# A change to a kernel

A Trainium2 kernel in raw Bass. Each change is traced through the code before it is run; then its result is given, and at the end why.

## The inputs

From the reference program:

~~~python
D_MODEL = 1024
BATCH = 1
SEQ = 512
DEPTH = 2
N_MIXERS = 2
EPS = 1e-6
NEG_INF = -1e30
HG_HEADS = 8
HG_DK = 128
HG_DV = D_MODEL // HG_HEADS
HG_CHUNK = 64
NSA_HEADS = 16
NSA_KV = 4
NSA_GROUP = NSA_HEADS // NSA_KV
NSA_HD = D_MODEL // NSA_HEADS
CMP_LEN = 32
CMP_STRIDE = 16
SEL_LEN = 64
SEL_TOPK = 16
WINDOW = 512
Q_BLOCK = 32
FORCED_SCORE = 1e4
D_FF = 2816
CONV_W = 3
DEPTH_2 = 1
D_MIX = D_MODEL
ATT_WIDTH = D_MIX // 2
POOL_WIDTH = D_MIX - ATT_WIDTH
HEAD_DIM = 64
N_HEADS = ATT_WIDTH // HEAD_DIM
IDX_HEADS = 4
IDX_DIM = 64
IDX_ROPE_DIM = 32
INDEX_TOPK = 256
POOL_WINDOWS = (2, 4, 8, 16)
N_POOL_GROUPS = len(POOL_WINDOWS)
POOL_CH = POOL_WIDTH // N_POOL_GROUPS
ROPE_THETA = 10000.0
NORM_EPS = 1e-6
Q_BLOCK_2 = 128
IN_SPLITS = (ATT_WIDTH, ATT_WIDTH, ATT_WIDTH, IDX_HEADS * IDX_DIM, IDX_DIM, IDX_HEADS, POOL_WIDTH)
IN_COLS = sum(IN_SPLITS)
_drawn_inputs = setup_inputs
def setup_inputs(seed=0):
    out = dict(first_inputs(seed))
    for name, value in second_inputs(seed + 1).items():
        if name != "x":
            out[name + "_2"] = value
    return out
def setup_inputs(seed=0):
    import zlib
    import numpy as np
    out = dict(_drawn_inputs(seed))
    spreads = {}
    factors = {'norm_mix': 4.153,
     'norm_ffn': 4.608,
     'hg_gnorm': 6.855,
     'nsa_cmp_pe': 4.018,
     'ffn_conv_b': 6.146,
     'ffn1_norm_2': 4.722,
     'mix_norm_2': 4.058,
     'q_norm_2': 8.0,
     'k_norm_2': 8.0,
     'ffn2_norm_2': 7.487,
     'pool_scale_2': 2.713}
    for name, (base, spread) in spreads.items():
        noise = np.random.default_rng([zlib.crc32(name.encode()), seed]).standard_normal(out[name].shape)
        drawn = base * np.exp(spread * noise) if base else spread * noise
        out[name] = __import__('jax').numpy.asarray(drawn.astype(out[name].dtype))
    for name, factor in factors.items():
        out[name] = (out[name] * factor).astype(out[name].dtype)
    return out
~~~

## The kernel

This version passes the check below. Parts that the changes do not touch are left out, as marked.

~~~python
import numpy as np
import concourse.bass as bass
import concourse.mybir as mybir
F32 = mybir.dt.float32
F32R = mybir.dt.float32r
I32 = mybir.dt.int32
ALU = mybir.AluOpType
ACT = mybir.ActivationFunctionType
AX = mybir.AxisListType
P = 128
S = 512
D = 1024
KD = D // P
TT = S // P
FF = 2816
KF = FF // P
EPS = 1e-6
NEG = -1e30
RAW = 4
# ... lines 20 to 24 left out
class Engine:
    def __init__(self, prog, name, raw):
        self.prog, self.name, self.e = prog, name, raw
        self.sem = prog.nc.alloc_semaphore("done_" + name)
        self.n = 0
        self.seen = {}
    def did(self, instruction, name=None):
        instruction.then_inc(self.sem, 1)
        self.n += 1
        if name is not None:
            self.prog.events[name] = Event(self, self.n, self.prog.loop)
        return instruction
    def wait(self, *names):
        for name in names:
            self.prog.wait(self, name)
    def reach(self, sem, const, step=0):
        loop = self.prog.loop
        if loop is None or step == 0:
            if const > 0:
                self.e.wait_ge(sem, const)
        else:
            assert const > 0, const
            self.e.wait_ge(sem, loop["i"] * step + const)
            self.settle()
    def settle(self, always=False):
        if (always or self.name in ("scalar", "gpsimd")) and self.prog.loop is not None:
            self.e.sem_inc(self.prog.settled[self.name], 1)
class Program:
    def __init__(self, nc, per_loop):
# ... lines 54 to 56 left out
        self.events = {}
# ... lines 58 to 63 left out
        self.settled = {n: nc.alloc_semaphore("settled_" + n) for n in ("scalar", "gpsimd", "vector", "tensor")}
        self.engines = [self.v, self.a, self.g, self.p, self.s]
    def wait(self, eng, name):
        loop = self.loop
        ev = self.events.get(name)
        here = ev is not None and loop is not None and ev.loop is loop
        if not here:
            if ev is not None:
                const = ev.const
                if ev.loop is not None:
                    L = ev.loop
                    const += (L["count"] - 1) * L["per"][ev.eng.name]
                key = (ev.eng.name, None)
                if eng.seen.get(key, 0) < const:
                    eng.e.wait_ge(ev.eng.sem, const)
                    eng.seen[key] = const
            if loop is not None and name in loop["last"]:
                producer, k = loop["last"][name]
                src = next(x for x in self.engines if x.name == producer)
                self.wait_iter(eng, src, loop["base"][producer] + k - loop["per"][producer])
            return
        self.wait_iter(eng, ev.eng, ev.const)
# ... lines 86 to 98 left out
    def run_loop(self, name, count, body):
        base = {e.name: e.n for e in self.engines}
# ... lines 101 to 119 left out
    cols, at = [], {}
    def put(name, a):
        a = np.asarray(a, np.float32).reshape(P, -1)
        at[name] = (sum(c.shape[1] for c in cols), a.shape[1])
# ... lines 124 to 141 left out
    for tag, half in (("", 32), ("_i", 16)):
# ... lines 143 to 150 left out
class Kernel:
    def __init__(self, nc, io, const_at, per_loop):
        self.nc, self.io, self.const_at = nc, io, const_at
        self.pr = Program(nc, per_loop)
        self.v, self.a, self.g, self.p, self.s = self.pr.engines
        nc_alloc = nc.alloc_sbuf_tensor_at
        self.at = (nc.sbuf_base + 31) // 32 * 32
        self.used = 0
        def sb(name, shape, dt=F32, at=None):
            size = int(np.prod(shape[1:])) * 4
            if at is None:
                at = self.at
                self.at += (size + 31) // 32 * 32
            assert at + size <= nc.sbuf_usable_end, (name, at + size)
            return nc_alloc(name, shape, dt, offset=at)
        self.sb = sb
        width = const_at['ones'][0] + P
        self.const = sb("const", [P, width])
        self.xT = sb("xT", [P, KD, S])
        self.h_at = self.at
        self.h_hi = sb("h_hi", [P, KD, S], F32R)
        self.h_lo = sb("h_lo", [P, KD, S], F32R)
# ... lines 173 to 178 stand in the diff
        self.cvec = sb("cvec", [P, KD])
        self.vecs = sb("vecs", [P, 4, P])
        self.small = sb("small", [P, 256])
        self.scr_at = self.at
        self.arena = self.at
        self.ps = nc.alloc_psum_tensor("ps", [P, 8, S], F32)
        sem = nc.alloc_semaphore
# ... lines 186 to 196 left out
        self.M = 0
# ... lines 198 to 200 left out
    def load_const(self, dst, src):
        self.nc.scalar.dma_start(dst, src).then_inc(self.s_const, 16)
        self.n_const += 16
    def load_unit(self, halves, k=0, step=0):
        u = self.U + k
        slot = u % RAW
        assert step % RAW == 0
        self.s.reach(self.s_lo, u + 1, step)
        for dst, src in halves(self.w_raw[slot]):
            self.nc.sync.dma_start(dst, src).then_inc(self.s_raw[slot], 16)
    def split_unit(self, cols=1024, k=0, step=0, view=None):
# ... lines 212 to 221 left out
        self.nc.vector.tensor_tensor(pick(lo), pick(raw), pick(hi).bitcast(F32),
                                     ALU.subtract).then_inc(self.s_lo, 1)
# ... lines 224 to 232 left out
    def group_done(self, eng, k, step=0):
        eng.reach(self.s_mm, self.U + k + 1 + SPL, step)
    def mod_unit(self, layer, part, kt, acc, k, step=0):
        m = self.M + k
        raw = self.m_raw[m % 2]
        if m >= 2:
            self.g.reach(self.s_mac, m - 1, step)
        cols = bass.ds(part * D, D) if not isinstance(part, int) else slice(part * D, (part + 1) * D)
        self.nc.gpsimd.dma_start(raw[:, :], self.io["ada_w"][layer, kt * P:(kt + 1) * P, cols]) \
            .then_inc(self.s_m[m % 2], 16)
        self.v.reach(self.s_m[m % 2], 16 * (m // 2 + 1), 8 * step)
        if m >= 1:
            self.v.reach(self.s_mac, m, step)
        if kt == 0:
            ins = self.nc.vector.tensor_scalar(acc, raw[:, :], self.cvec[:, kt:kt + 1], None, ALU.mult)
        else:
            ins = self.nc.vector.scalar_tensor_tensor(acc, raw[:, :], self.cvec[:, kt:kt + 1], acc,
                                                      ALU.mult, ALU.add)
        ins.then_inc(self.s_mac, 1)
    def mod_finish(self, layer, part, slot, bank):
        self.p.reach(self.s_mac, self.M)
        self.p.wait(f"bank{bank}")
        for n in range(KD):
            ins = self.nc.tensor.matmul(self.ps[:, bank, n:n + 1], self.m_acc[:, slot, n * P:(n + 1) * P],
                                        self.c("ones")[:, 0:1], start=True, stop=True)
        self.p.did(ins, "mod_sum")
        self.v.wait("mod_sum")
        self.v.did(self.nc.vector.tensor_tensor(self.mod[:, layer, part, :], self.ps[:, bank, 0:KD],
                                                self.mod_b[:, layer, part, :], ALU.add), f"bank{bank}")
        self.pr.events[f"mod{layer}{part}"] = self.pr.events[f"bank{bank}"]
# ... lines 263 to 270 left out
    def k_tiles(w, u, cols):
        for kk in range(2):
            kt = 2 * u + kk
            width = cols.stop - cols.start if isinstance(cols, slice) else 512
            yield (kk, slice(0, width)), w[kt * P:(kt + 1) * P, cols]
# ... lines 276 to 286 left out
    def token_products(self, u, banks, width=512):
# ... lines 288 to 298 left out
    def group(self, k, step, banks, pieces, kind="feature", width=512, next_width=None, extra=None):
        self.group_load(k, step, pieces)
        for u in range(4):
            self.p.wait(*([f"h{2 * u}", f"h{2 * u + 1}"]))
            if u == 0:
                self.p.wait(*[f"bank{b}" for b in banks])
            if kind == "feature":
                self.multiply_unit(self.feature_products(u, banks), k + u, step)
            else:
                self.multiply_unit(self.token_products(u, banks, width), k + u, step)
            w = width if u < 2 else (next_width or 512)
            view = None if w == 512 else (lambda t, w=w: t[:, :].rearrange("p (a b) -> p a b", a=2)[:, :, 0:w])
            self.split_unit(k=k + u + 2, step=step, view=view)
            if extra:
                extra(u)
    def square_sum(self, kt, bank=7):
        self.a.wait(f"x{kt}", f"sq_used{kt % 2}")
        sq = self.sq[kt % 2]
        self.a.did(self.nc.scalar.activation(sq[:, :], self.xT[:, kt, :], ACT.Square), f"sq{kt % 2}")
        self.p.wait(f"sq{kt % 2}")
        if kt == 0:
            self.p.wait(f"bank{bank}")
        ins = self.nc.tensor.matmul(self.ps[:, bank, :], self.c("ones"), sq[:, :],
                                    start=kt == 0, stop=kt == KD - 1)
# ... lines 323 to 325 left out
    def norm(self, scale, bias, need, bank=7, into_x=False):
        nc = self.nc
        for kt in range(KD):
            self.square_sum(kt, bank)
        self.a.wait(f"sq_used{(KD - 1) % 2}")
        self.a.did(nc.scalar.activation(self.rstd[:, :], self.ps[:, bank, :], ACT.Ln, bias=self.eps,
                                        scale=1.0 / D), f"bank{bank}")
# ... lines 333 to 336 left out
        for kt in range(KD):
# ... lines 338 to 346 left out
            self.a.did(nc.scalar.activation(hi, t[:, :], ACT.Identity, bias=bias(kt)) if bias else
                       nc.scalar.activation(hi, t[:, :], ACT.Copy), f"hh{kt % 2}")
            if kt:
                self.low_part(kt - 1, bias)
        if not into_x:
            self.low_part(KD - 1, bias)
    def low_part(self, kt, bias):
        nc, t, hi, lo = self.nc, self.nt[kt % 4], self.h_hi[:, kt, :].bitcast(F32), self.h_lo[:, kt, :]
        self.v.wait(f"hh{kt % 2}")
        self.v.did(nc.vector.scalar_tensor_tensor(lo, t[:, :], bias(kt), hi, ALU.add, ALU.subtract) if bias else
                   nc.vector.tensor_tensor(lo, t[:, :], hi, ALU.subtract), f"h{kt}")
    def norm_scratch(self, base):
        n = next(self.names)
        self.sq = [self.sb(f"sq{n}_{i}", [P, S], at=base + i * 2048) for i in range(2)]
        self.nt = [self.sb(f"nt{n}_{i}", [P, S], at=base + (2 + i) * 2048) for i in range(4)]
        self.rstd = self.sb(f"rstd{n}", [P, S], at=base + 6 * 2048)
    def start(self):
        nc, io = self.nc, self.io
        nc.vector.sem_inc(self.s_lo, RAW)
        nc.tensor.sem_inc(self.s_mm, SPL)
        nc.vector.sem_inc(self.v.sem, 8); self.v.n = 8
# ... lines 368 to 373 stand in the diff
        rows = self.sb("vec_rows", [P, 4, P], at=self.arena + 16384)
        at = {}
        def vec(tile, name, src, n):
            lo = sum(k for (t, k) in at.values() if t == tile)
            at[name] = (tile, n)
            self.load_const(rows[lo:lo + n, tile, :], src)
            return self.vecs[:, tile, lo:lo + n]
        self.mod_b = vec(0, "ada_b", io["ada_b"].rearrange("l (r p) -> (l r) p", p=P), 96) \
            .rearrange("p (l a k) -> p l a k", l=2, a=6)
        self.c_in = vec(0, "c", io["c"].rearrange("b (k p) -> (b k) p", p=P), KD)
        self.lbp = vec(0, "hg_lb", io["hg_lb"].rearrange("a (k p) -> (a k) p", p=P), 16) \
            .rearrange("p (a k) -> p a k", a=2)
        self.gn = vec(0, "hg_gnorm", io["hg_gnorm"], 1)
        self.norms = {}
        for name in ("norm_mix", "norm_ffn", "final_norm", "ffn1_norm_2", "mix_norm_2", "ffn2_norm_2"):
            src = io[name]
# ... lines 390 to 392 left out
        self.pool_scale = vec(1, "pool_scale", io["pool_scale_2"].rearrange("l (k p) -> (l k) p", p=P), 4)
        self.conv = []
        for layer in range(2):
            w = vec(2 + layer, f"conv_w{layer}", io["ffn_conv_w"][layer].rearrange("w (k p) -> (w k) p", p=P), 3 * KF)
            bias = vec(2 + layer, f"conv_b{layer}", io["ffn_conv_b"][layer].rearrange("(k p) -> k p", p=P), KF)
            self.conv.append((w.rearrange("p (w k) -> p w k", w=3), bias))
        n_rows = [sum(k for (t, k) in at.values() if t == tile) for tile in range(4)]
        small = self.small
        self.eps, self.lb, self.oml = small[:, 0:1], small[:, 8:16], small[:, 16:24]
        for e in (self.v, self.a, self.p, self.g):
            e.reach(self.s_const, self.n_const)
        self.v.did(nc.vector.memset(self.eps, EPS), "eps")
        self.a.wait("eps")
        for tile, n in enumerate(n_rows):
# ... lines 407 to 411 left out
        self.a.did(nc.scalar.activation(self.cvec[:, :], self.c_in, ACT.Silu), "c_act")
        self.v.wait("c_act")
        for kt in range(KD):
            b = kt % 4
            if kt >= 4:
                self.p.wait(f"bank{b}")
            for t in range(TT):
                ins = nc.tensor.transpose(self.ps[:, b, t * P:(t + 1) * P], xin[:, t, kt * P:(kt + 1) * P],
                                          self.c("ident"))
            self.p.did(ins, "xt")
# ... lines 422 to 434 stand in the diff
        mx, e0, e1 = sc[:, 40:48], sc[:, 48:56], sc[:, 56:64]
        l0, l1 = self.lbp[:, 0, :], self.lbp[:, 1, :]
        v.did(nc.vector.tensor_tensor(mx, l0, l1, ALU.max), "lb_t"); v.wait("lb_t")
        v.did(nc.vector.tensor_tensor(e0, l0, mx, ALU.subtract), "lb_t")
        v.did(nc.vector.tensor_tensor(e1, l1, mx, ALU.subtract), "lb_t")
        a.wait("lb_t")
        a.did(nc.scalar.activation(sc[:, 48:64], sc[:, 48:64], ACT.Exp), "lb_e")
        v.wait("lb_e")
        v.did(nc.vector.tensor_tensor(mx, e0, e1, ALU.add), "lb_t"); v.wait("lb_t")
# ... lines 444 to 446 left out
    def modulation_scales(self, layer):
        nc, v = self.nc, self.v
        for part, gain in ((1, "norm_mix"), (4, "norm_ffn")):
            if f"mod{layer}{part}" not in self.pr.events or f"ms{layer}{part}" in self.pr.events:
                continue
            dst = self.mod[:, layer, part, :]
            v.wait(f"mod{layer}{part}")
            v.did(nc.vector.scalar_tensor_tensor(dst, dst, 1.0, self.norms[gain][:, layer * KD:(layer + 1) * KD],
                                                         ALU.add, ALU.mult),
# ... lines 456 to 459 left out
    def hgrn_in(self):
# ... lines 461 to 464 left out
        def half(gi, k, step, cols, part, acc, more=None):
            banks = range(4 * gi, 4 * gi + 4)
            def extra(u):
# ... lines 468 to 474 left out
        for gi in range(2):
            banks = half(gi, 0, 0, slice(D + gi * 512, D + gi * 512 + 512), 2, self.m_acc[:, 0, :])
# ... lines 477 to 485 left out
        def body(i):
            for gi in range(2):
                banks = half(gi, 4 * gi, 8, bass.ds(i * 2048 + gi * 512, 512), i + 3, self.m_acc[:, bass.ds(i + 1, 1), :])
                for n, e in enumerate((a, v, a, v)):
                    dst = self.proj[:, bass.ds(i * 16 + gi * 4 + n, 1), :]
# ... lines 491 to 503 left out
        for gi in range(2):
            banks = half(gi, 0, 0, slice(3 * D + gi * 512, 3 * D + gi * 512 + 512), 5, self.m_acc[:, 3, :], log_gate)
# ... lines 506 to 510 left out
    def hgrn_mix(self):
        nc, v, a, g, p = self.nc, self.v, self.a, self.g, self.p
        pr = self.proj
# ... lines 514 to 540 left out
        def body(i):
            heads = []
# ... lines 543 to 571 left out
            def turn(H):
                for src, ready, bank, done in ((vs, "vs", 3, "v_turned"), (kd, "kd", 4, "kd_turned")):
                    p.wait(ready, f"bank{bank}")
# ... lines 575 to 590 left out
            def states(H):
                j = H["j"]
                v.wait(f"st{j}", f"o{j}", f"ebl{j}")
                for c in range(TT - 1):
                    add = self.ps[:, 5, c * P:(c + 1) * P]
# ... lines 596 to 645 left out
            def place_scores(n, H, m):
                r, j = n % 3, H["j"]
                mask = self.c2[f"level{m}"].bitcast(I32).unsqueeze(1).broadcast_to([P, TT, P])
# ... lines 649 to 670 left out
        for e in (a, v, p, g):
            e.wait("ready", *[f"bank{n}" for n in range(8)])
# ... lines 673 to 676 left out
        sq, rst = diff[0:2], [self.proj[:, 8 + kt, :] for kt in range(KD)]
        a.wait("scT0", "scT1", "G0", "G1", "G2", "bank5", "S0", "S1", "S2")
        for kt in range(KD):
# ... lines 680 to 688 left out
        a.wait(f"hn_used{(KD - 1) % 2}")
        a.did(nc.scalar.activation(rst[KD - 1], self.ps[:, KD - 1, :], ACT.Ln, bias=self.eps, scale=1.0 / P), "bank7")
        a.wait("bank7")
        for kt in range(KD):
            a.did(nc.scalar.activation(rst[kt], rst[kt], ACT.Exp, scale=-0.5), f"hn_rst{kt}")
        v.wait("bank6", "scT0", "scT1")
        for kt in range(KD + 1):
# ... lines 696 to 713 left out
        for kt in range(KD):
# ... lines 715 to 718 left out
    def out_proj(self, w, gain, need, extra=None):
        nc = self.nc
        for gi in range(2):
            banks = range(4 * gi, 4 * gi + 4)
# ... lines 723 to 735 left out
    def ffn(self, name, gate_w, up_w, down_w, gain, conv=None, need=(), extra=None, after_up=None):
# ... lines 737 to 740 left out
        def up_group(f0, k, step, banks, ex=None):
# ... lines 742 to 775 left out
            for j in range(2):
# ... lines 777 to 779 left out
                a.wait(f"bank{banks[2 + j]}")
# ... lines 781 to 815 left out
        for kt in range(2):
# ... lines 817 to 824 left out
        for kt in range(4 * n + 2, KF):
# ... lines 826 to 843 left out
    def attend(self, blocks, mx):
        nc, v, a, p = self.nc, self.v, self.a, self.p
        def scores(m, B):
            j, jp, w = m % 4, m % 2, B["n"] * P
            sc, mxc = self.at_s[j][:, 0:w], mx[:, j:j + 1]
            p.wait(f"sc_read{jp}", *B["ready"])
# ... lines 850 to 854 left out
            v.did(nc.vector.tensor_tensor_reduce(sc, self.ps[:, jp, 0:w], B["bias"], 1.0, -3e38,
                                                 ALU.add, ALU.max, mxc), f"sc_read{jp}")
# ... lines 857 to 860 left out
        def turn(m, B):
# ... lines 862 to 870 left out
            dst, src = self.at_t[jp][:, 0:w], self.ps[:, 2 + jp, 0:w]
# ... lines 872 to 894 left out
    def nsa_weights(self):
        nc, io = self.nc, self.io
# ... lines 897 to 899 left out
        for kv in range(2):
            nc.scalar.dma_start(self.w1[:, kv, :, :], io["nsa_cmp_w1"][0, kv].rearrange("(l d) h -> d l h", d=64)) \
                .then_inc(self.s_c2, 16)
            nc.scalar.dma_start(self.w2[:, kv, :], io["nsa_cmp_w2"][0, kv]).then_inc(self.s_c2, 16)
        nc.scalar.dma_start(self.pe_rows, io["nsa_cmp_pe"][0].rearrange("a l d -> (a l) d")).then_inc(self.s_c2, 16)
        self.n_c2 += 5 * 16
    def nsa_in(self):
# ... lines 907 to 928 left out
        for gi, (kind, pieces, dsts) in enumerate(groups):
            banks = range(4 * (gi % 2), 4 * (gi % 2) + 4)
# ... lines 931 to 933 left out
            for n, b in enumerate(banks):
                if kind == "feature":
                    dst, tile = dsts[n]
                    s = 0.125 if dst is self.nq else 1.0
                    a.did(nc.scalar.activation(dst[:, 2 * tile, :], self.ps[0:64, b, :], ACT.Copy, scale=s), f"half{b}")
                    v.wait(f"half{b}")
# ... lines 940 to 946 left out
    def nsa_compress(self):
# ... lines 948 to 951 left out
        peT, bias = self.tmp("c_peT", [64, 64]), self.tmp("c_bias", [64, 2])
# ... lines 953 to 976 left out
        ins = nc.tensor.matmul(self.ps[0:64, 5, 0:124], self.w2[:, 0, :], hs[:, 0, :, :], start=True, stop=True)
# ... lines 978 to 989 left out
    def nsa_mix(self):
        nc, v, a, p, g = self.nc, self.v, self.a, self.p, self.g
        at = [self.h_at]
# ... lines 993 to 1001 left out
        at[0] = self.attention_scratch("n", at[0])
# ... lines 1003 to 1005 left out
        base = self.arena + 49152
# ... lines 1007 to 1018 left out
        def body(i):
            a.wait("qk0", "qk1", "cs")
# ... lines 1021 to 1023 left out
            for t in range(TT):
                for j in range(4):
                    c0 = (t * 4 + j) * 32
# ... lines 1027 to 1030 left out
            for j in range(4):
                dst = self_bc[:, :].rearrange("p (t j n) -> p t j n", t=TT, j=4)[:, :, j, :]
                v.did(nc.vector.tensor_scalar(dst, Cc.rearrange("p (t n) -> p t n", t=TT),
                                              slope[:, bass.ds(4 * i + j, 1)], None, ALU.mult), "bc")
            v.wait("bc", "cs")
# ... lines 1036 to 1066 left out
            for half in range(2):
                dst = o_tok[:, 2 * half:2 * half + 2, bass.ds(256 * i, 256)].rearrange("p t (j d) -> p t j d", j=4)
# ... lines 1069 to 1073 left out
            for j in range(4):
# ... lines 1075 to 1097 left out
                for br in range(2):
                    for t in range(TT):
                        first, last = br == 0 and t == 0, br == 1 and t == TT - 1
                        blocks.append(dict(
                            n=t + 1, q=qst[:, j, t * P:(t + 1) * P],
                            k=self.nk[:, bass.ds(i + 4 * br, 1), 0:(t + 1) * P],
                            bias=bs[jb][:, (3 - t) * P:S], bias_ready=(f"bias{jb}",), ready=("qst",),
# ... lines 1105 to 1117 left out
    def token_to_h(self, src, first, count):
        nc = self.nc
        for n in range(count):
# ... lines 1121 to 1130 left out
            self.pr.events[f"bank{b}"] = self.pr.events[f"h{kt}"]
    def dsa_weights(self):
        nc, io, at = self.nc, self.io, self.arena + 89344
        self.pool_w = self.sb("pool_w", [P, 4, P], at=at)
        self.qk_gain = self.sb("qk_gain", [P, 2, 64], at=at + 2048)
        nc.scalar.dma_start(self.pool_w[:, :, :], io["pool_w_2"][0].rearrange("g c d -> c g d")).then_inc(self.s_c2, 16)
        for n, name in enumerate(("q_norm_2", "k_norm_2")):
            nc.scalar.dma_start(self.qk_gain[:, n, :], io[name].partition_broadcast(P)
                                if len(io[name].shape) == 1 else io[name][0].partition_broadcast(P)) \
                .then_inc(self.s_c2, 16)
        self.n_c2 += 48
    def dsa_in(self):
        nc, v, a, w, ar = self.nc, self.v, self.a, self.io["w_in_2"][0], self.arena
        self.tq = self.sb("dsa_q", [P, TT, S], at=ar)
        self.tk = self.sb("dsa_k", [P, TT, S], at=ar + 8192)
        self.tv = self.sb("dsa_v", [P, TT, S], at=ar + 16384)
        self.ti = self.sb("dsa_i", [P, TT, 324], at=ar + 24576)
        self.mask = self.sb("dsa_mask", [P, 10 * P], at=ar + 29760)
        self.qT = self.sb("dsa_qT", [64, 8, S], at=ar + 34880)
        self.kT = self.sb("dsa_kT", [64, 8, S], at=ar + 51264)
        self.iT = self.sb("dsa_iT", [64, 5, S], at=ar + 67648)
# ... lines 1152 to 1160 stand in the diff
                    self.group_done(e, 3)
                src = self.ps[:, b, 0:width]
                e.did(nc.scalar.activation(dst[:, n, :], src, ACT.Copy) if e is a
# ... lines 1164 to 1188 stand in the diff
            self.p.did(ins, f"ho{b}")
# ... lines 1190 to 1291 stand in the diff
        o_tok = self.sb("d_o", [P, TT, S], at=self.arena)
        st = self.sb("d_st", [P, 32], at=self.arena + 8192)
        mxs, rs, fac = st[:, 0:4], st[:, 8:16].rearrange("p (j t) -> p j t", j=2), \
# ... lines 1295 to 1301 stand in the diff
            for j in range(2):
                a.wait(f"q_used{j}")
                a.did(nc.scalar.activation(qst[j][:, :].unsqueeze(1), self.qT[:, bass.ds(2 * i + j, 1), :], ACT.Copy), f"qst{j}")
                def combine(j=j):
                    v.wait("exp0", "exp1", "exp2", "exp3")
                    v.did(nc.vector.reciprocal(fac[:, j, :], rs[:, j, :]), "fac")
                    v.wait("fac", "pv")
                    v.did(nc.vector.tensor_tensor(o_tok[:, :, bass.ds(128 * i + 64 * j, 64)],
                                                  self.ps[:, 4 + j, 0:256].rearrange("p (t d) -> p t d", t=TT),
                                                  fac[:, j, :].unsqueeze(2).broadcast_to([P, TT, 64]), ALU.mult),
                          f"bank{4 + j}")
                def used(j=j):
                    self.pr.events[f"q_used{j}"] = p.prog.events[f"qk{1}"]
                for t in range(TT):
                    blocks.append(dict(
                        n=t + 1, q=qst[j][:, t * P:(t + 1) * P],
                        k=self.kT[:, bass.ds(2 * i + j, 1), 0:(t + 1) * P],
                        bias=self.mask[:, off[t]:off[t] + (t + 1) * P], bias_ready=(), ready=(f"qst{j}",),
                        v=lambda s, j=j: self.tv[:, s, bass.ds(128 * i + 64 * j, 64)],
                        out=self.ps[:, 4 + j, t * 64:t * 64 + 64], out_ready=(f"bank{4 + j}",),
                        rs=rs[:, j, t:t + 1], before=nothing,
                        after_q=used if t == TT - 1 else nothing,
                        done=combine if t == TT - 1 else nothing))
            self.attend(blocks, mxs)
        self.pr.run_loop("dsa_heads", 4, body)
# ... lines 1327 to 1332 stand in the diff
            p.did(nc.tensor.matmul(self.ps[:, b, :], self.pool_w[:, n, :], self.u[:, n, :], start=True, stop=True), f"pw{n}")
            v.wait(f"pw{n}")
            v.did(nc.vector.tensor_scalar(self.u[:, n, :], self.ps[:, b, :], self.pool_scale[:, n:n + 1], None,
                                          ALU.mult), f"bank{b}")
            a.wait(f"bank{b}")
            a.did(nc.scalar.activation(self.h_hi[:, 4 + n, :], self.u[:, n, :], ACT.Copy), f"hh{n}")
            v.wait(f"hh{n}")
            v.did(nc.vector.tensor_tensor(self.h_lo[:, 4 + n, :], self.u[:, n, :], self.h_hi[:, 4 + n, :].bitcast(F32),
                                          ALU.subtract), f"h{4 + n}")
    def store_x(self):
        nc = self.nc
        ot = self.sb("out_tok", [P, TT, D], at=self.arena)
        out = self.io["out"].rearrange("b (t p) d -> p (b t) d", p=P)
        for t in range(TT):
            for half in range(2):
                b = (2 * t + half) % 8
                self.p.wait(f"bank{b}", *[f"x{n}" for n in range(KD)])
                for j in range(4):
                    kt = half * 4 + j
# ... lines 1352 to 1361 left out
def program(nc, io, const_at, per_loop):
    K = Kernel(nc, io, const_at, per_loop)
    K.names = iter(range(100))
    K.s_c2 = nc.alloc_semaphore("phase_constants_landed")
    K.n_c2 = 0
    def phase_constants(base, names):
        K.c2 = {}
        for n in names:
# ... lines 1370 to 1372 left out
            nc.scalar.dma_start(t[:, :], K.io["const2"][:, o:o + w]).then_inc(K.s_c2, 16)
# ... lines 1374 to 1384 left out
    for j, part in enumerate(range(2, 6)):
# ... lines 1386 to 1388 left out
    K.v.wait("mod_sum")
    K.out_proj(K.io["hg_w_out"][0], lambda kt: K.mod[:, 0, 2, kt:kt + 1], ("mod02",),
               extra=lambda u: K.mod_unit(1, 5, u, K.m_acc[:, 0, :], u))
# ... lines 1392 to 1397 left out
    K.v.wait("mod_sum")
    K.ffn("ffn_a", K.io["ffn_w_up"][0][:, 0:FF], K.io["ffn_w_up"][0][:, FF:2 * FF], K.io["ffn_w_down"][0],
          lambda kt: K.mod[:, 0, 5, kt:kt + 1], conv=K.conv[0], need=("mod05",),
          extra=lambda i, m: K.mod_unit(1, i, m, K.m_acc[:, bass.ds(i, 1), :], m, 8))
    for part in range(5):
# ... lines 1403 to 1440 left out
_OUT = (1, S, D)
def kernel(**inputs):
# ... lines 1443 to 1445 left out
    small = const_at["ones"][0] + P
    arrays = {"const": np.ascontiguousarray(table[:, :small]), "const2": table}
    arrays.update({n: np.ascontiguousarray(a) for n, a in inputs.items()})
    def build(per_loop):
        nc = bacc.Bacc("TRN2", target_bir_lowering=False, num_devices=1)
        io = {}
        for n, a in arrays.items():
            io[n] = nc.dram_tensor("in_" + n, a.shape, mybir.dt.from_np(a.dtype), kind="ExternalInput").ap()
        io["out"] = nc.dram_tensor("out", _OUT, F32, kind="ExternalOutput").ap()
        return nc, program(nc, io, const_at, per_loop)
    _, counts = build({})
    nc, _ = build(counts)
    r = run_bass_kernel_spmd(nc, [{"in_" + n: a for n, a in arrays.items()}], core_ids=[0])
    return r.results[0]["out"]
~~~

## The check

Each version is built for the chip and then run in the instruction-level simulator with its race detector on. The run must end, and the outputs must be finite and agree with the reference within bounds. A version can fail by a data race, a semaphore race, a deadlock, NaN or inf, wrong values, a read of memory that it has not written, or a refusal by the build. The simulator fills memory that was never written with NaN and refuses most reads of bytes that still belong to an earlier tile.

## Change 1, to the kernel above

~~~diff
--- before.py
+++ after.py
@@ -173,6 +173,7 @@
         self.w_raw = [sb(f"w_raw{i}", [P, 1024]) for i in range(RAW)]
         self.w_hi = [sb(f"w_hi{i}", [P, 1024], F32R) for i in range(SPL)]
         self.w_lo = [sb(f"w_lo{i}", [P, 1024], F32R) for i in range(SPL)]
+        self.m_at = self.at
         self.m_raw = [sb(f"m_raw{i}", [P, 1024]) for i in range(2)]
         self.m_acc = sb("m_acc", [P, 5, 1024])
         self.mod = sb("mod", [P, 2, 6, KD])
@@ -368,6 +369,15 @@
         nc.scalar.sem_inc(self.a.sem, 8); self.a.n = 8
         nc.gpsimd.sem_inc(self.g.sem, 8); self.g.n = 8
         nc.tensor.sem_inc(self.p.sem, 8); self.p.n = 8
+        first = [self.m_raw[0][:, :], self.m_raw[1][:, :]] + [self.m_acc[:, k, :] for k in (2, 3, 4)]
+        self.s_first = [nc.alloc_semaphore(f"first_mod_landed{k}") for k in range(len(first))]
+        def load_first(u):
+            self.s.wait(f"first{u % len(first)}")
+            nc.sync.dma_start(first[u % len(first)], io["ada_w"][0, u % KD * P:(u % KD + 1) * P,
+                                                                 u // KD * D:(u // KD + 1) * D]) \
+                .then_inc(self.s_first[u % len(first)], 16)
+        for u in range(len(first)):
+            load_first(u)
         xin = self.sb("xin", [P, TT, D], at=self.arena)
         self.load_const(self.const[:, :], io["const"])
         self.load_const(xin[:, :, :], io["x"].rearrange("b (t p) d -> p (b t) d", p=P))
@@ -422,13 +432,24 @@
             self.a.wait("xt")
             self.a.did(nc.scalar.activation(self.xT[:, kt, :], self.ps[:, b, :], ACT.Copy), f"bank{b}")
             self.pr.events[f"x{kt}"] = self.pr.events[f"bank{b}"]
-        for part in range(2):
-            self.v.wait("mod_sum") if part else None
-            for kt in range(KD):
-                self.mod_unit(0, part, kt, self.m_acc[:, part, :], kt)
-            self.M += KD
-            self.mod_finish(0, part, part, 4 + part)
-        self.split_unit_later = 2
+        for u in range(2 * KD):
+            part, kt, slot = u // KD, u % KD, u % len(first)
+            if u >= len(first):
+                load_first(u)
+            acc = self.m_acc[:, part, :]
+            self.v.reach(self.s_first[slot], 16 * (u // len(first) + 1))
+            if kt == 0:
+                ins = nc.vector.tensor_scalar(acc, first[slot], self.cvec[:, kt:kt + 1], None, ALU.mult)
+            else:
+                self.v.wait("mac")
+                ins = nc.vector.scalar_tensor_tensor(acc, first[slot], self.cvec[:, kt:kt + 1], acc, ALU.mult, ALU.add)
+            self.v.did(ins, "mac")
+            self.pr.events[f"first{slot}"] = self.pr.events["mac"]
+            if kt == KD - 1:
+                self.p.wait("mac")
+                self.mod_finish(0, part, part, 4 + part)
+        self.g.wait("mac")
+        self.v.wait("mod_sum")
     def lower_bounds(self):
         nc, v, a = self.nc, self.v, self.a
         sc = self.small
@@ -1152,9 +1173,22 @@
         self.u = self.sb("dsa_u", [P, 4, S], at=ar + 77888)
         groups = [("token", 1536, 324, self.ti), ("token", 0, 512, self.tq), ("token", 512, 512, self.tk),
                   ("token", 1024, 512, self.tv), ("feature", 1860, 512, self.u)]
+        self.dsa_scratch()
+        rounds = iter([(t, n) for t in range(1, TT) for n in range(P // 8)])
+        def top_k_rounds(count):
+            for _ in range(count):
+                self.top_k_round(*next(rounds))
+        beside = {1: [lambda: self.index_heads(), lambda: None, lambda: self.index_scores(1),
+                      lambda: (self.index_scores(2), self.index_scores(3), top_k_rounds(3))],
+                  2: [lambda: (self.head_norm(0), top_k_rounds(3))] + 3 * [lambda: top_k_rounds(4)],
+                  3: [lambda: (self.head_norm(1), top_k_rounds(3)), lambda: top_k_rounds(4), lambda: top_k_rounds(4),
+                      lambda: (self.heads_out(self.tq, 8, self.qT, 0.125, 0, "rot_q"), top_k_rounds(4))],
+                  4: 3 * [lambda: top_k_rounds(4)] + [lambda: (self.heads_out(self.tk, 8, self.kT, 1.0, 6, "rot_k"),
+                                                               top_k_rounds(3))]}
         for gi, (kind, c0, width, dst) in enumerate(groups):
             banks = range(4 * (gi % 2), 4 * (gi % 2) + 4)
-            self.group(0, 0, banks, lambda u: self.k_tiles(w, u, slice(c0, c0 + width)), kind=kind, width=width)
+            self.group(0, 0, banks, lambda u: self.k_tiles(w, u, slice(c0, c0 + width)), kind=kind, width=width,
+                       extra=(lambda u, gi=gi: beside[gi][u]()) if gi in beside else None)
             for n, b in enumerate(banks):
                 e = (a, v)[n % 2]
                 if n < 2:
@@ -1164,25 +1198,34 @@
                       else nc.vector.tensor_copy(dst[:, n, :], src), f"bank{b}")
                 self.pr.events[f"g{gi}_{n}"] = self.pr.events[f"bank{b}"]
             self.U += 4
-    def rotate(self, x, heads, half, cs, sn, tables=None):
-        nc, v = self.nc, self.v
+        assert next(rounds, None) is None
+    def dsa_scratch(self):
+        nc, at = self.nc, self.m_at
+        self.rt = [self.sb(f"rt{j}", [P, 1024], at=at + j * 4096) for j in range(4)]
+        self.relu = [self.sb(f"relu{j}", [P, S], at=at + 16384 + j * 2048) for j in range(2)]
+        self.sq_qk = self.sb("dsa_sq", [P, TT, S], at=self.arena + 51264)
+        self.ss = self.sb("dsa_ss", [P, 2, 32], at=self.arena + 86080)
+        self.tabs = self.sb("dsa_tab", [P, 4, P], at=self.arena + 86080 + 256)
+        self.mask_off = [0, P, 3 * P, 6 * P]
+        self.n_scores = 0
+        self.v.reach(self.s_c2, self.n_c2)
+    def rotate(self, e, x, heads, half, tables, name):
         x1, x2 = x[:, :, :, 0:half], x[:, :, :, half:2 * half]
         t = [b[:, 0:TT * heads * half].rearrange("p (t h d) -> p t h d", t=TT, h=heads) for b in self.rt]
-        c1, s2, c2, s1 = tables or (cs, sn, cs, sn)
+        c1, s2, c2, s1 = tables
         def wide(tb):
             return tb.rearrange("p (t d) -> p t d", t=TT).unsqueeze(2).broadcast_to([P, TT, heads, half])
-        v.wait("rot")
-        v.did(nc.vector.tensor_tensor(t[0], x1, wide(c1), ALU.mult))
-        v.did(nc.vector.tensor_tensor(t[1], x2, wide(s2), ALU.mult))
-        v.did(nc.vector.tensor_tensor(t[2], x2, wide(c2), ALU.mult))
-        v.did(nc.vector.tensor_tensor(t[3], x1, wide(s1), ALU.mult), "rot")
-        v.wait("rot")
-        v.did(nc.vector.tensor_tensor(x1, t[0], t[1], ALU.subtract))
-        v.did(nc.vector.tensor_tensor(x2, t[2], t[3], ALU.add), "rot")
-    def heads_out(self, x, heads, dst, scale, base):
+        e.did(e.e.tensor_tensor(t[0], x1, wide(c1), ALU.mult), name)
+        e.did(e.e.tensor_tensor(t[1], x2, wide(s2), ALU.mult), name)
+        e.did(e.e.tensor_tensor(t[2], x2, wide(c2), ALU.mult), name)
+        e.did(e.e.tensor_tensor(t[3], x1, wide(s1), ALU.mult), name)
+        e.wait(name)
+        e.did(e.e.tensor_tensor(x1, t[0], t[1], ALU.subtract), name)
+        e.did(e.e.tensor_tensor(x2, t[2], t[3], ALU.add), name)
+    def heads_out(self, x, heads, dst, scale, base, ready):
         for h in range(heads):
             b = base + h % 2
-            self.p.wait(f"bank{b}", "rot")
+            self.p.wait(f"bank{b}", ready)
             for t in range(TT):
                 ins = self.nc.tensor.transpose(self.ps[0:64, b, t * P:(t + 1) * P], x[:, t, h * 64:(h + 1) * 64],
                                                self.c("ident"))
@@ -1190,102 +1233,87 @@
             self.a.wait(f"ho{b}")
             self.a.did(self.nc.scalar.activation(dst[:, h, :], self.ps[0:64, b, :], ACT.Copy, scale=scale), f"bank{b}")
             self.pr.events["heads"] = self.pr.events[f"bank{b}"]
+    def index_heads(self):
+        v, ti = self.v, self.ti
+        v.wait(*[f"g0_{n}" for n in range(TT)])
+        v.did(self.nc.vector.tensor_scalar(ti[:, :, 320:324], ti[:, :, 320:324], (4 ** -0.5) * (64 ** -0.5),
+                                           None, ALU.mult), "wi")
+        ci, si = self.c2["cos_i"], self.c2["sin_i"]
+        self.rotate(v, ti[:, :, 0:320].rearrange("p t (h d) -> p t h d", d=64), 5, 16, (ci, si, ci, si), "rot_i")
+        self.heads_out(ti, 5, self.iT, 1.0, 0, "rot_i")
+        v.did(self.nc.vector.tensor_copy(self.mask[:, 0:P], self.c2["tri"]), "sc0")
+    def index_scores(self, t):
+        nc, v, a, p = self.nc, self.v, self.a, self.p
+        w = (t + 1) * P
+        m = self.mask[:, self.mask_off[t]:self.mask_off[t] + w]
+        for h in range(4):
+            j = self.n_scores % 2
+            self.n_scores += 1
+            rl = self.relu[j][:, 0:w]
+            p.wait("heads", f"bank{2 + j}")
+            p.did(nc.tensor.matmul(self.ps[:, 2 + j, 0:w], self.iT[:, h, t * P:(t + 1) * P], self.iT[:, 4, 0:w],
+                                   start=True, stop=True), f"is{j}")
+            a.wait(f"is{j}", f"relu_used{j}")
+            a.did(nc.scalar.activation(rl, self.ps[:, 2 + j, 0:w], ACT.Relu), f"bank{2 + j}")
+            v.wait(f"bank{2 + j}", "wi")
+            wc = self.ti[:, t, 320 + h:321 + h]
+            if h == 0:
+                v.did(nc.vector.tensor_scalar(m, rl, wc, None, ALU.mult), "acc")
+            else:
+                v.wait("acc")
+                v.did(nc.vector.scalar_tensor_tensor(m, rl, wc, m, ALU.mult, ALU.add), "acc")
+            self.pr.events[f"relu_used{j}"] = self.pr.events["acc"]
+        v.wait("acc")
+        v.did(nc.vector.tensor_tensor(m[:, t * P:w], m[:, t * P:w], self.c2["tri"], ALU.add), f"sc{t}")
+    def top_k_round(self, t, n):
+        nc, v = self.nc, self.v
+        m = self.mask[:, self.mask_off[t]:self.mask_off[t] + (t + 1) * P]
+        mx8 = self.small[:, 192:200]
+        v.wait("mr", f"sc{t}")
+        v.did(nc.vector.max(mx8, m), "m8")
+        v.wait("m8")
+        v.settle(True)
+        v.did(nc.vector.match_replace(m, mx8, m, -3.3e38), "mr")
+        if n == P // 8 - 1:
+            v.wait("mr")
+            v.did(nc.vector.tensor_scalar(m, m, -3.2e38, NEG, ALU.is_gt, ALU.mult), "mask")
+    def head_norm(self, n):
+        nc, v, a, g = self.nc, self.v, self.a, self.g
+        x, name = (self.tq, self.tk)[n], ("rot_q", "rot_k")[n]
+        gain, sq, ss, tabs = self.qk_gain[:, n, :], self.sq_qk, self.ss[:, n, :], self.tabs
+        x4 = x[:, :, :].rearrange("p t (h d) -> p (t h) d", d=64)
+        cs, sn = self.c2["cos"], self.c2["sin"]
+        ready = [f"g{n + 1}_{t}" for t in range(TT)]
+        a.wait("ssum", *ready)
+        a.did(nc.scalar.activation(sq[:, :, :], x[:, :, :], ACT.Square), "qsq")
+        v.wait("rot_q")
+        for k, (tb, off_g) in enumerate(((cs, 0), (sn, 32), (cs, 32), (sn, 0))):
+            v.did(nc.vector.tensor_tensor(tabs[:, k, :].rearrange("p (t d) -> p t d", t=TT),
+                                          tb.rearrange("p (t d) -> p t d", t=TT),
+                                          gain[:, off_g:off_g + 32].unsqueeze(1).broadcast_to([P, TT, 32]),
+                                          ALU.mult), "tab")
+        v.wait("qsq")
+        v.did(nc.vector.tensor_reduce(ss, sq[:, :, :].rearrange("p t (h d) -> p (t h) d", d=64), AX.X, ALU.add), "ssum")
+        a.wait("ssum")
+        a.did(nc.scalar.activation(ss, ss, ACT.Ln, bias=self.eps, scale=1.0 / 64), "sln")
+        a.wait("sln")
+        a.did(nc.scalar.activation(ss, ss, ACT.Exp, scale=-0.5), "sln")
+        g.wait("sln", "tab", "rot_i", *ready)
+        g.did(nc.gpsimd.tensor_tensor(x4, x4, ss.unsqueeze(2).broadcast_to([P, 32, 64]), ALU.mult), name)
+        g.wait(name)
+        self.rotate(g, x[:, :, :].rearrange("p t (h d) -> p t h d", d=64), 8, 32,
+                    [tabs[:, k, :] for k in range(4)], name)
     def dsa_mix(self):
         nc, v, a, p, g = self.nc, self.v, self.a, self.p, self.g
-        hb = self.h_at
-        self.rt = [self.sb(f"rt{j}", [P, 1024], at=hb + j * 4096) for j in range(4)]
-        sm = self.sb("dsa_small", [P, 256], at=hb + 16384 - 1024)
-        cs, sn, ci, si = (self.c2[n] for n in ("cos", "sin", "cos_i", "sin_i"))
-        for e in (v, p, a, g):
-            e.reach(self.s_c2, self.n_c2)
-            e.wait(*[f"bank{n}" for n in range(8)])
-        v.did(nc.vector.tensor_scalar(self.ti[:, :, 320:324], self.ti[:, :, 320:324], (4 ** -0.5) * (64 ** -0.5),
-                                      None, ALU.mult), "wi")
-        i4 = self.ti[:, :, 0:320].rearrange("p t (h d) -> p t h d", d=64)
-        self.rotate(i4, 5, 16, ci, si)
-        self.heads_out(self.ti, 5, self.iT, 1.0, 0)
-        off = [0, P, 3 * P, 6 * P]
-        rl = [self.sb(f"relu{j}", [P, S], at=hb + 16384 + j * 2048) for j in range(2)]
-        n = 0
-        v.did(nc.vector.tensor_copy(self.mask[:, 0:P], self.c2["tri"]), "sc0")
-        for t in range(1, TT):
-            w = (t + 1) * P
-            m = self.mask[:, off[t]:off[t] + w]
-            for h in range(4):
-                j = n % 2
-                n += 1
-                p.wait("heads", f"bank{2 + j}")
-                p.did(nc.tensor.matmul(self.ps[:, 2 + j, 0:w], self.iT[:, h, t * P:(t + 1) * P], self.iT[:, 4, 0:w],
-                                       start=True, stop=True), f"is{j}")
-                a.wait(f"is{j}", f"relu_used{j}")
-                a.did(nc.scalar.activation(rl[j][:, 0:w], self.ps[:, 2 + j, 0:w], ACT.Relu), f"bank{2 + j}")
-                v.wait(f"bank{2 + j}", "wi")
-                wc = self.ti[:, t, 320 + h:321 + h]
-                if h == 0:
-                    v.did(nc.vector.tensor_scalar(m, rl[j][:, 0:w], wc, None, ALU.mult), "acc")
-                else:
-                    v.wait("acc")
-                    v.did(nc.vector.scalar_tensor_tensor(m, rl[j][:, 0:w], wc, m, ALU.mult, ALU.add), "acc")
-                self.pr.events[f"relu_used{j}"] = self.pr.events["acc"]
-            v.wait("acc")
-            v.did(nc.vector.tensor_tensor(m[:, t * P:w], m[:, t * P:w], self.c2["tri"], ALU.add), f"sc{t}")
-        sq = self.sb("dsa_sq", [P, TT, S], at=self.arena + 51264)
-        ss, tabs = self.sb("dsa_ss", [P, 32], at=hb + 24576), self.sb("dsa_tab", [P, 4, P], at=hb + 24576 + 128)
-        for n, (x, dst, scale) in enumerate(((self.tq, self.qT, 0.125), (self.tk, self.kT, 1.0))):
-            gain = self.qk_gain[:, n, :]
-            x4 = x[:, :, :].rearrange("p t (h d) -> p (t h) d", d=64)
-            a.wait("ssum", f"g{n + 1}_0", f"g{n + 1}_1", f"g{n + 1}_3")
-            v.wait(f"g{n + 1}_0", f"g{n + 1}_2", "rot")
-            a.did(nc.scalar.activation(sq[:, :, :], x[:, :, :], ACT.Square), "qsq")
-            v.wait("qsq")
-            v.did(nc.vector.tensor_reduce(ss[:, :], sq[:, :, :].rearrange("p t (h d) -> p (t h) d", d=64), AX.X, ALU.add), "ssum")
-            a.wait("ssum")
-            a.did(nc.scalar.activation(ss[:, :], ss[:, :], ACT.Ln, bias=self.eps, scale=1.0 / 64), "sln")
-            a.wait("sln")
-            a.did(nc.scalar.activation(ss[:, :], ss[:, :], ACT.Exp, scale=-0.5), "sln")
-            for k, (tb, off_g) in enumerate(((cs, 0), (sn, 32), (cs, 32), (sn, 0))):
-                v.did(nc.vector.tensor_tensor(tabs[:, k, :].rearrange("p (t d) -> p t d", t=TT),
-                                              tb.rearrange("p (t d) -> p t d", t=TT),
-                                              gain[:, off_g:off_g + 32].unsqueeze(1).broadcast_to([P, TT, 32]),
-                                              ALU.mult), "tab")
-            v.wait("sln", "tab")
-            v.did(nc.vector.tensor_tensor(x4, x4, ss[:, :].unsqueeze(2).broadcast_to([P, 32, 64]), ALU.mult), "rot")
-            self.rotate(x[:, :, :].rearrange("p t (h d) -> p t h d", d=64), 8, 32, None, None,
-                        tables=[tabs[:, k, :] for k in range(4)])
-            if n == 0:
-                self.heads_out(x, 8, dst, scale, 0)
+        hb, off = self.h_at, self.mask_off
         bufs = [self.sb(f"pool{j}", [P, 4, S], at=hb + 16384 + j * 8192) for j in range(2)]
-        mx8 = self.small[:, 192:200]
-        for t in range(1, TT):
-            w = (t + 1) * P
-            m = self.mask[:, off[t]:off[t] + w]
-            def rounds(i, m=m, t=t):
-                v.wait("mr", f"sc{t}")
-                v.did(nc.vector.max(mx8, m), "m8")
-                v.wait("m8")
-                v.settle(True)
-                v.did(nc.vector.match_replace(m, mx8, m, -3.3e38), "mr")
-            for i in range(P // 8):
-                rounds(i)
-            v.wait("mr")
-            v.did(nc.vector.tensor_scalar(m, m, -3.2e38, NEG, ALU.is_gt, ALU.mult), "mask")
-        self.heads_out(self.tk, 8, self.kT, 1.0, 0)
-        a.wait("heads")
-        g.wait("acc", "rot", "heads")
+        g.wait(*[f"g4_{n}" for n in range(TT)], "heads")
         src = self.u
         for step in range(4):
             sh, dst = 1 << step, bufs[step % 2]
             g.wait("pl")
             g.did(nc.gpsimd.tensor_tensor(dst[:, step:4, sh:S], src[:, step:4, sh:S], src[:, step:4, 0:S - sh], ALU.add))
             g.did(nc.gpsimd.tensor_copy(dst[:, step:4, 0:sh], src[:, step:4, 0:sh]), "pl")
-            d, uu = dst[:, step, :], self.u[:, step, :]
-            v.wait("pl")
-            corr = self.c2["corr"][:, step * 16:(step + 1) * 16]
-            v.did(nc.vector.tensor_tensor(d[:, 0:16], d[:, 0:16], corr, ALU.mult), "pc")
-            v.wait("pc")
-            v.did(nc.vector.scalar_tensor_tensor(uu, d, 1.0 / (2 * sh), uu, ALU.mult, ALU.subtract), f"pooled{step}")
-            self.pr.events["pooled"] = self.pr.events[f"pooled{step}"]
-            g.wait(f"pooled{step}")
             src = dst
         self.attention_scratch("d", hb)
         qst = [self.sb(f"d_q{j}", [64, S], at=hb + 12288 + j * 2048) for j in range(2)]
@@ -1295,7 +1323,7 @@
             st[:, 16:24].rearrange("p (j t) -> p j t", j=2)
         self.forget("q_used0", "q_used1", *self.ATTEND_EVENTS)
         for e in (a, v, p):
-            e.wait("mask", "rot", "heads", "pooled", "relu_used0", "relu_used1", *[f"bank{n}" for n in range(8)])
+            e.wait("mask", "rot_q", "rot_k", "heads", "relu_used0", "relu_used1", *[f"bank{n}" for n in range(8)])
         def body(i):
             nothing = lambda: None
             blocks = []
@@ -1327,6 +1355,16 @@
         for e in (a, v, p):
             e.wait("bank4", "bank5", "qst0", "qst1", "pv")
         self.token_to_h(o_tok, 0, 4)
+        v.wait("pl")
+        for n in range(4):
+            d, uu = bufs[n % 2][:, n, :], self.u[:, n, :]
+            v.did(nc.vector.tensor_tensor(d[:, 0:16], d[:, 0:16], self.c2["corr"][:, n * 16:(n + 1) * 16],
+                                          ALU.mult), f"pc{n}")
+        for n in range(4):
+            d, uu = bufs[n % 2][:, n, :], self.u[:, n, :]
+            v.wait(f"pc{n}")
+            v.did(nc.vector.scalar_tensor_tensor(uu, d, 1.0 / (2 << n), uu, ALU.mult, ALU.subtract), f"pooled{n}")
+        p.wait("pooled3")
         for n in range(4):
             b = 4 + n
             p.wait(f"bank{b}")
~~~

### Trace

1. The hunks, in order.
- `m_at` records where `m_raw` begins.
- `start` adds five landing slots (`m_raw[0]`, `m_raw[1]`, `m_acc` rows 2, 3, 4), five semaphores and sync-queue loads.
- The first two modulation parts leave `mod_unit` for a direct loop.
- `dsa_in` gains work beside groups 1 to 4: index heads, scores, top-k rounds, head norms and transposes.
- `rotate` takes an engine. Scratch moves from `h_at` to `m_at` and to the arena.
- `dsa_mix` keeps only the GpSimd pool sums before the head loop. The "pooled" wait goes.
- The pool correction and subtraction move behind `token_to_h(o_tok, 0, 4)`.

2. First modulation: are the loads and slots ordered? Units run u=0..15. Loads 0..4 meet no event `first0..4` and go at once. u=5 uses slot 0, waits `first0` (the "mac" of u=0), and the vector waits for 16·(5//5+1)=32. u=15 uses slot 0 again and waits for 64, after loads 0, 5, 10 and 15. Each reload waits for the slot's reader, so no two loads share a semaphore in flight. The accumulators are rows 0 and 1 and the slots are rows 2 to 4, so they are disjoint. `self.v.wait("mac")` covers the accumulation chain.

3. `self.M` now stays 0 and `s_mac` and `s_m` start at 0, so the counts agree. `mod_finish` calls `reach(self.s_mac, 0)`, which is skipped, but `self.p.wait("mac")` stands in front. Later GpSimd DMAs into `m_raw` follow `self.g.wait("mac")`. Later vector writes to `m_acc` follow `self.v.wait("mod_sum")`. That closes the PE read of both rows.

4. Does the scratch fit? `m_raw` and `m_acc` hold 8192+20480=28672 bytes. `rt` takes 16384 and `relu` 4096, ending at 20480. In the arena, `u` ends at 86080, `ss` at 86336 and `tabs` at 88384, below `pool_w` at 89344. `dsa_sq` occupies 51264 to 59456, inside `kT`. `kT` is written only after "rot_k", which follows "sln" and therefore the reduction of `sq`.

5. Do the rounds add up? `rounds` has 3·16=48. Group 1 takes 3, group 2 takes 3+12=15, group 3 takes 3+4+4+4=15, and group 4 takes 12+3=15. The sum is 48, and the assertion holds. The first round comes after `index_scores(3)` in the same callback.

6. PSUM banks. Group 1 multiplies into 4..7 while heads use 0,1 and scores 2,3. Group 3 uses 4..7 while `heads_out` uses 0,1. Group 4 uses 0..3 while `heads_out(..., 6, "rot_k")` uses 6,7. Each writer waits `bank{b}`, and group 2 waits banks 0..3 at u=0. These are disjoint or ordered.

7. Does `rotate` on GpSimd race with the vector over `rt`? `g.wait("sln", "tab", "rot_i", *ready)` follows the vector's last `rt` read. `head_norm(1)` rewrites `tabs` on the vector after `v.wait("rot_q")`, so the GpSimd reads are done. The second norm's GpSimd work then waits "tab". All operands are SBUF F32, legal there. The Trainium skill's GPSIMD page says consecutive Pool instructions are not a barrier between cores, but here each core reads only its own partitions, and the `name` wait sits between the products and the sums.

8. `s_c2`: in `dsa_in` and `dsa_mix` only the vector reaches it now. The PE reads `pool_w` after `p.wait("pooled3")`, which the vector signals after its own reach. The call order of `dsa_weights` is in left-out lines.

9. Pool sums. Step 0 writes `bufs[0]` tiles 0..3, step 1 `bufs[1]` tiles 1..3, step 2 `bufs[0]` tiles 2..3, step 3 `bufs[1]` tile 3. The wanted results are `bufs[0]` tile 0, `bufs[1]` tile 1, `bufs[0]` tile 2 and `bufs[1]` tile 3, exactly what `bufs[n % 2][:, n, :]` picks. Within the sums nothing is overwritten. The start is ordered by the `g4_*` waits, which follow the last products reading h.

10. Do those bytes survive until the moved read? `h_hi` is [128, 8, 512] F32R, 16384 bytes from `h_at`, so `h_lo` starts at `h_at + 16384`. `bufs[0]` is at `hb + 16384`, 8192 bytes. It is exactly `h_lo[:, 0:4, :]`, and `bufs[1]` is `h_lo[:, 4:8, :]`. The loop's queries end at 16384, so they do not reach it; the extent of `attention_scratch` is left out.

11. `self.token_to_h(o_tok, 0, 4)` then turns the attention output into h tiles 0..3. Its middle is left out, but it ends in events `h{kt}`, and the output projection needs both high and low parts of those tiles, just as the pool half writes `h_hi[:, 4 + n, :]` and `h_lo[:, 4 + n, :]`. So `h_lo[:, 0:4, :]` is written there, and the moved code reads `bufs[0]` tiles 0 and 2 afterwards. The sums of pool groups 0 and 2 are replaced by low parts. On a chip the result there is finite and near `-u`.

12. Is the overwrite even ordered after the GpSimd writes? Before the change, GpSimd's sums fed "pooled", and ACT, vector and PE all waited for it before the loop. The new list is `"mask", "rot_q", "rot_k", "heads", "relu_used0", "relu_used1"` and the banks. "rot_k" is a GpSimd event that precedes the pool sums, so it covers none of them. No printed line in the head loop waits on GpSimd. `v.wait("pl")` stands after `token_to_h`. So GpSimd's writes to `bufs[0]` and the writes to `h_lo[:, 0:4, :]` have no printed order between them. Whether `run_loop` joins GpSimd at its end is in left-out lines; the explicit waits that follow loops suggest it does not.

13. The remaining moved lines: `p.wait("pooled3")` orders the PE's reads of `u`, since each vector increment fires at completion and 3 is the last. The writes to `h_lo[:, 4:8]` come after the reads of `bufs[1]` on the vector.

14. Weighing: the overlap of `bufs[0]` with `h_lo` tiles 0..3 breaks the version either way. The first thing met is the unordered pair, GpSimd writing the pool sums against the h write in `token_to_h`, which the race detector should report. If a hidden loop barrier orders them, wrong values in pool groups 0 and 2 would still follow on a chip. The forecast is a data race.

Verdict before the run: it fails with a data race (chance of passing: 5 in 100).

### Result

The version failed with a data race.

~~~text
RaceCondition: Single-core race (core 0)
WRITE(h_lo_52) without proper synchronization with prior op WRITE(pool0_13914) which is Pool instruction #233, but this WRITE is only synchronized with Pool instructions through #232.
Prior Instruction I-13920 :  PL TensorTensor wait:S[done_vector]>=1367 out=[dt.float32@pool0_13914_set+1:[[2048, 128], [512, 4], [1, 511]]] in=[dt.float32@dsa_u_12649_set+1:[[2048, 128], [512, 4], [1, 511]], dt.float32@dsa_u_12649_set:[[2048, 128], [512, 4], [1, 511]]] op=AluOpType.add  update:S[done_gpsimd]++1
Current Instruction I-14409 : DVE TensorTensor wait:S[done_scalar]>=820 out=[dt.float32r@h_lo_52_set:[[4096, 128], [1, 512]]] in=[dt.float32@ps_set:[[4096, 128], [1, 512]], dt.float32@h_hi_51_set:[[4096, 128], [1, 512]]] op=AluOpType.subtract  update:S[done_vector]++1
~~~

## Trying a fix

Steps 10 to 12 found this fault: Pool instruction #233, I-13920, is the step-0 add into `bufs[0]` (`pool0_13914`, shift 1, 511 columns); DVE I-14409 is the overlapping `h_lo_52` write in `token_to_h`. The vector was synchronized only through #232. Consuming the sums before that call supplies order and lifetime.

~~~diff
--- before.py
+++ after.py
@@ -1355,5 +1355,4 @@
         for e in (a, v, p):
             e.wait("bank4", "bank5", "qst0", "qst1", "pv")
-        self.token_to_h(o_tok, 0, 4)
         v.wait("pl")
         for n in range(4):
@@ -1365,4 +1364,6 @@
             v.wait(f"pc{n}")
             v.did(nc.vector.scalar_tensor_tensor(uu, d, 1.0 / (2 << n), uu, ALU.mult, ALU.subtract), f"pooled{n}")
+        v.wait("pooled3")
+        self.token_to_h(o_tok, 0, 4)
         p.wait("pooled3")
         for n in range(4):
~~~

The vector waits for the last "pl", whose count covers every pool sum, corrects and consumes both buffers, then waits "pooled3" before any h low part is written. The sums still run beside the head loop. The patch takes no space and adds no loop increment. The remaining risks are the left-out extent of `attention_scratch`, the lifetime of `corr`, and a later race that this one hid; none has printed evidence against it. Chance of passing: 88 in 100.

The patched version passed the check.

The run confirms the cause and that the patched order passes; it was not run on a chip. The patch cures the fault: the pool sums still overlap the head loop, and only the placing of the correction behind `token_to_h` is given up. That the `h_lo` write stands inside `token_to_h` is inferred from left-out lines. No run tested `v.wait("pooled3")` alone, so its need is not proven.

## Why change 1 failed

The rule, from the message and the code: a write needs a wait that covers the other engine's earlier write to the same bytes. Before the change, "pooled" ordered every pool sum and its reading before the loop. A chip would be harmed too: in the failing order, low parts replace pool tiles 0 and 2 before the correction reads them, even if the Pool writes finished long before (not run).

The trace in hindsight. The forecast was right. Steps 10 to 12 decided it. Step 9's "Within the sums nothing is overwritten" is false as written: step 2 of the sums rewrites `bufs[0]` tiles 2 and 3, and step 3 rewrites `bufs[1]` tile 3. The wanted results are not overwritten there, so its conclusion holds. Step 11 inferred the `h_lo` writes from left-out lines, and the message names such a write. Step 12 left open whether `run_loop` joins GpSimd; the message settles that nothing carried Vector past Pool #232. The wrong values for pool groups 0 and 2, the second fault named in steps 11 and 14, were not run. The patched version does not have it, because it reads both pool buffers before `token_to_h`. The extent of `attention_scratch` stays unprinted; the passing run reports no conflict with it.

To carry over. When the consumer of a scratch buffer moves later, list every write to the bytes it shares with other tensors in between, and check that the wait removed with the consumer did not also order those writes after the producer on another engine.
